# A change to a kernel

A Trainium2 kernel in Tile for eight cores. Each change is traced through the code before it is run; then its result is given, and at the end why.

## The inputs

From the reference program:

~~~python
D_MODEL = 1024
BATCH = 1
SEQ = 1024
DEPTH = 1
MEM_LEN = 256
N_MLSTM_HEADS = 4
MLSTM_HEAD_DIM = 128
MLSTM_WIDTH = N_MLSTM_HEADS * MLSTM_HEAD_DIM
CONV_WIDTH = 4
MLSTM_CHUNK = 128
N_DIFF_HEADS = 4
DIFF_QK_DIM = 64
DIFF_V_DIM = 2 * DIFF_QK_DIM
DIFF_WIDTH = N_DIFF_HEADS * DIFF_V_DIM
Q_BLOCK = 128
N_MEM_HEADS = 4
MEM_HEAD_DIM = 128
MEM_WIDTH = N_MEM_HEADS * MEM_HEAD_DIM
MIX_WIDTH = MLSTM_WIDTH + DIFF_WIDTH + MEM_WIDTH
IN_WIDTHS = (MLSTM_WIDTH, MLSTM_WIDTH, MLSTM_WIDTH,
             2 * N_DIFF_HEADS * DIFF_QK_DIM, 2 * N_DIFF_HEADS * DIFF_QK_DIM, DIFF_WIDTH, DIFF_WIDTH,
             MEM_WIDTH, MEM_WIDTH)
IN_WIDTH = 4608
NORM_EPS = 1e-6
kernel_name = 'hybrid_mlstm_diffattn_memxattn'
_first_inputs = setup_float32
_narrow_inputs = setup_float32
~~~

The reference program's inputs, by name, type and shape, before any split over the cores:

~~~text
x: bfloat16 [1, 1024, 1024]
mem: bfloat16 [1, 256, 1024]
norm_g: bfloat16 [1, 1024]
w_in: bfloat16 [1, 1024, 4608]
conv_w: bfloat16 [1, 4, 512]
conv_b: bfloat16 [1, 512]
wq_m: bfloat16 [1, 4, 128, 128]
wk_m: bfloat16 [1, 4, 128, 128]
wv_m: bfloat16 [1, 4, 128, 128]
w_if: bfloat16 [1, 1536, 8]
b_if: bfloat16 [1, 8]
mnorm_g: bfloat16 [1, 512]
skip_m: bfloat16 [1, 512]
lam_q1: bfloat16 [1, 64]
lam_k1: bfloat16 [1, 64]
lam_q2: bfloat16 [1, 64]
lam_k2: bfloat16 [1, 64]
dnorm_g: bfloat16 [1, 512]
mem_norm_g: bfloat16 [1, 1024]
w_mem_kv: bfloat16 [1, 1024, 1024]
w_out: bfloat16 [1, 1536, 1024]
final_g: bfloat16 [1024]
~~~

## The kernel

This version passes the check below. Parts that the changes do not touch are left out, as marked.

~~~python
from collections import deque
from concourse import mybir, bass
from concourse.libnrt import PhysicalAddress, get_dma_mask_from_physical, logical_to_physical_core_id
from concourse.masks import make_identity
BF = mybir.dt.bfloat16
F32 = mybir.dt.float32
ALU = mybir.AluOpType
ACTF = mybir.ActivationFunctionType
AX = mybir.AxisListType
ENG = mybir.EngineType
GROUPS = [list(range(8))]
NEG = -1.0e30
EPS = 1e-6
HF = (slice(0, 512), slice(512, 1024))
def input_shard_spec():
    return {"x": (None, ("core_a", "core_b", "hbm"), None)}
def bc(ap, shape):
    return ap.to_broadcast(shape)
class Ctx:
    pass
class Banks:
    def __init__(self, nc, ps, wsb, hT):
        self.nc, self.ps, self.wsb, self.hT, self.q = nc, ps, wsb, hT, deque()
    def bank(self, name, shape=(128, 512), dt=F32):
        return self.ps.tile(list(shape), dt, name=name, tag="b", bufs=8)
    def add(self, cost, fn):
        self.q.append((cost, fn))
    def fill(self, t):
        while self.q and t > 0:
            cost, fn = self.q.popleft()
            fn()
            t -= cost
    def projB(self, i, evac, name):
        for hf in range(2):
            box = []
            def step(k, hf=hf, box=box):
                if k == 0:
                    box.append(self.bank("%s%d" % (name, hf)))
                self.nc.tensor.matmul(box[0][:], self.wsb[:, i, k], self.hT[:, k, HF[hf]], start=(k == 0), stop=(k == 7))
            for k in range(8):
                self.add(0.263, lambda k=k, step=step: step(k))
            self.add(0, lambda hf=hf, box=box: evac(hf, box[0]))
    def projA(self, i, evac, name):
        for g in range(2):
            box = []
            def step(c, k, g=g, box=box):
                if not box:
                    box.append(self.bank("%s%d" % (name, g), (128, 4, 128)))
                t0 = (4 * g + c) * 128
                self.nc.tensor.matmul(box[0][:, c], self.hT[:, k, t0:t0 + 128], self.wsb[:, i, k],
                                      start=(k == 0), stop=(k == 7))
            for c in range(4):
                for k in range(8):
                    self.add(0.066, lambda c=c, k=k, step=step: step(c, k))
            self.add(0, lambda g=g, box=box: evac(g, box[0]))
    def silu2(self, i, th, z, name):
        def evac(h, p):
            self.nc.scalar.activation(out=th[:, HF[h]], in_=p[:], func=ACTF.Tanh, scale=0.5)
            self.nc.vector.scalar_tensor_tensor(out=z[:, HF[h]], in0=th[:, HF[h]], scalar=1.0, in1=p[:],
                                                op0=ALU.add, op1=ALU.mult)
        self.projB(i, evac, name)
def kernel(tc, ins, outs):
    nc = tc.nc
    out = outs[0]
    pid = nc.partition_id()
    SYNC_DEP = mybir.DependencyInfo(mybir.DependencyClass.Sync, mybir.DependencyReason.DATA)
# ... lines 67 to 82 stand in the diff
        hcol = head * 128
        wsb = sb([128, 5, 8, 128], BF, "wsb")
        w_in = ins["w_in"][0]
        def load_w(i):
            if i == 3:
                off = hcol + (1 - role) * 512 + 3072
            elif i == 4:
                off = hcol + 4096
            else:
                off = hcol + role * 1536 + 512 * i
            return nc.sync.dma_start(out=wsb[:, i], in_=rows(w_in[:, bass.ds(off, 128)], 8))
        load_w(0)
        wm = sb([128, 3, 128], BF, "wm")
        for j, n in enumerate(("wq_m", "wk_m", "wv_m")):
            nc.sync.dma_start(out=wm[:, j], in_=ins[n][0][bass.ds(head, 1), :, :].rearrange("o d e -> d (o e)"))
        wif = sb([128, 3, 8], BF, "wif")
        nc.sync.dma_start(out=wif[:], in_=ins["w_if"][0].rearrange("(j c) g -> c j g", c=512)[bass.ds(hcol, 128)])
        warm = sb([128, 2], F32, "warm")
        nc.vector.memset(warm[:], 1.0)
        nc.scalar.activation(out=warm[:, 0:1], in_=warm[:, 1:2], func=ACTF.Sqrt)
        ident = sb([128, 128], BF, "ident")
# ... lines 104 to 112 stand in the diff
        nc.gpsimd.affine_select(out=maskT[:], in_=maskT[:], compare_op=ALU.is_ge, fill=NEG, base=0,
                                pattern=[[1, 128]], channel_multiplier=-1)
# ... lines 115 to 162 stand in the diff
                    nc.vector.tensor_tensor(out=mine[:, sl], in0=xT[c][:],
                                            in1=bc(gT_[:, sl].unsqueeze(2), [128, 2, 128]), op=ALU.mult)
# ... lines 165 to 216 stand in the diff
                for k, hf in [(k, hf) for k in range(6) for hf in range(2)] + [(6, 0), (7, 0), (6, 1), (7, 1)]:
                    nc.tensor.matmul(xp[hf][:], wsb[:, 0, k], hT[:, k, HF[hf]], start=(k == 0), stop=(k == 7))
                nc.scalar.copy(p0[:, 4:516], xp[0][:])
                nc.vector.tensor_copy(p0[:, 516:1028], xp[1][:])
        def after_bcast(dma):
            tc.add_manual_dep(dma.ins, trig0.ins.name, SYNC_DEP, reason="queue behind gather")
            return dma
        after_bcast(load_w(1))
        w_out_sb = sb([128, 12, 1024], BF, "w_out_sb")
        fgb = sb([128, 1024], BF, "fgb")
        def load_tail(trig):
            ds = [nc.sync.dma_start(out=w_out_sb[:, 4 * i:4 * i + 4], in_=rows(ins["w_out"][0][i * 512:(i + 1) * 512, :], 4))
                  for i in (2, 0, 1)]
            ds.append(nc.sync.dma_start(out=fgb[:], in_=ins["final_g"][:].unsqueeze(0).to_broadcast([128, 1024])))
            for d in ds:
                tc.add_manual_dep(d.ins, trig.ins.name, SYNC_DEP, reason="queue order")
        yT = sb([128, 8, 128], BF, "yT")
        yall = sb([128, 8, 128], BF, "yall")
        nc.gpsimd.memset(recv[:], 0.0)
# ... lines 236 to 279 stand in the diff
                rank = arm.logical % 8
                phys = lambda r: logical_to_physical_core_id(arm.logical - rank + r, arm.node_id_4, trn_type="TRN2")
                d = phys(0)
                pa = PhysicalAddress.from_phys(d)
                if rank != 0:
                    cc.remote_dma(yy[:, rank], yo[:], remote_sem=cc.sems[0], pid=pa.pnc, routing_id=pa.rid,
                                  dma_engine_mask=get_dma_mask_from_physical(arm.pa.phys, d))
                else:
                    n = sum(bin(get_dma_mask_from_physical(phys(r), d)).count("1") for r in range(1, 8))
                    cc.wait_entry_barrier(synchronizes=[yy[:]])
                    cc.wait_inc(cc.sems[0], n, acquire=[yy[:]])
        with tc.If(pid == 0):
# ... lines 292 to 307 stand in the diff
    g.after_bcast(g.load_w(3))
    g.after_bcast(g.load_w(2))
    ones_bf = sb([128, 128], BF, "ones_bf")
    nc.gpsimd.memset(ones_bf[:], 1.0)
    onesf = sb([128, 128], F32, "onesf")
    nc.gpsimd.memset(onesf[:], 1.0)
    zf = sb([128, 128], F32, "zf")
    nc.gpsimd.memset(zf[:], 0.0)
# ... lines 316 to 329 stand in the diff
    qT = sb([128, 1024], BF, "qT")
    kT = sb([128, 1024], BF, "kT")
    scb = sb([128, 8, 128], BF, "scb")
# ... lines 333 to 336 left out
    qcT = sb([128, 1024], BF, "qcT")
# ... lines 338 to 347 left out
    def q_rows(lhs, rhs, evac, name):
        for h in range(2):
            def go(h=h):
                p = bank("%s%d" % (name, h), (128, 4, 128))
                for c in range(4):
                    mm(p[:, c], lhs(4 * h + c), rhs(4 * h + c), start=True, stop=True)
                evac(h, p)
            add(0.27, go)
    def q_cols(w, src, evac, name):
        for hf in range(2):
            def go(hf=hf):
                p = bank("%s%d" % (name, hf))
                mm(p[:], w, src[:, HF[hf]], start=True, stop=True)
                evac(hf, p)
            add(0.263, go)
    def act_copy(dst, scale=1.0):
        return lambda h, p: nc.scalar.activation(out=dst(h), in_=p[:], func=ACTF.Copy, scale=scale)
    def dve_copy(dst, scale=1.0):
        return lambda h, p: nc.vector.tensor_scalar(dst(h), p[:], scale, None, ALU.mult)
    with tc.manual_schedule(engines={ENG.PE, ENG.Activation, ENG.DVE}):
        B.projA(1, lambda h, p: nc.scalar.activation(out=tho[:, 4 * h:4 * h + 4], in_=p[:], func=ACTF.Tanh, scale=0.5), "om_ps")
        fill(0.7)
        cv = []
        for hf in range(2):
            p = bank("cv%d" % hf)
            cv.append(p)
            mm(p[:], g.prm[:], g.brow[:], start=True, stop=False)
            for j in range(4):
                mm(p[:], g.diagw[:, j], xm[:, 1 + j + hf * 512:1 + j + hf * 512 + 512], start=False, stop=(j == 3))
        for hf in range(2):
# ... lines 378 to 419 stand in the diff
                t0 = (i * 2 + c) * 128
                mm(p[:, c], qcT[:, t0:t0 + 128], kmT[:], start=True, stop=True)
            nc.vector.tensor_reduce(out=mxn[:, i * 2:i * 2 + 2], in_=p[:], axis=AX.X, op=ALU.max, negate=True)
            for c in range(2):
                nc.gpsimd.tensor_scalar(dgm[:, 2 * i + c], ident[:], mxn[:, 2 * i + c:2 * i + c + 1], 1.0, ALU.mult, ALU.mult)
# ... lines 425 to 460 stand in the diff
        nc.vector.tensor_tensor_scan(out=Lm[:], data0=zf[0:8, :], data1=uT_ps[:], initial=0.0, op0=ALU.max, op1=ALU.max)
        cmx = sb([8, 128], F32, "cmx")
        nc.vector.tensor_copy(cmx[:], bc(Lm[:, 127:128], [8, 128]))
        fill(0.8)
        cm_ps = bank("cm_ps", (128, 8))
        mm(cm_ps[:], cmx[:], identf[0:8, 0:8], start=True, stop=True)
        nc.vector.tensor_tensor_scan(out=R_[:, 1:9], data0=zf[:, 0:8], data1=cm_ps[:], initial=0.0, op0=ALU.max, op1=ALU.max)
        fill(0.35)
# ... lines 469 to 477 stand in the diff
        nc.vector.tensor_tensor(out=E[:, 1], in0=R_[:, 0:8], in1=R_[:, 1:9], op=ALU.subtract)
# ... lines 479 to 499 stand in the diff
        def kv(lo, hi):
            for c in range(lo, hi):
                mm(kvp[c // 3][:, c % 3], kn[:, c], vw[:, c], start=True, stop=True)
        def cf(c):
            k = kvp[c // 3][:, c % 3]
            if c == 0:
                nc.vector.tensor_copy(Cf[:, 0], k)
            else:
                nc.vector.scalar_tensor_tensor(out=Cf[:, c], in0=Cf[:, c - 1], scalar=dec[:, c:c + 1], in1=k,
                                               op0=ALU.mult, op1=ALU.add)
            nc.gpsimd.tensor_copy(Cb[:, c], Cf[:, c])
        def w_go(h):
            nc.vector.tensor_tensor(out=W[:, 4 * h:4 * h + 4], in0=scb[:, 4 * h:4 * h + 4], in1=D[:, 4 * h:4 * h + 4], op=ALU.mult)
        def mst_go(a, hf):
            st = bank("mst%d_%d" % (a, hf))
            mm(st[:], kmT[:, a * 128:(a + 1) * 128], qcT[:, HF[hf]], start=True, stop=False)
            mm(st[:], ones_bf[:], dgm[:].rearrange("p c t -> p (c t)")[:, HF[hf]], start=False, stop=True)
            nc.scalar.activation(out=pT[:, a, HF[hf]], in_=st[:], func=ACTF.Exp)
        def av_go(c0):
            cs = range(c0, min(c0 + 3, 8))
            n = len(cs)
            p = bank("oc%d" % c0, (128, 3, 129))
            for c in cs:
                for a in range(2):
                    mm(p[:, c - c0], pT[:, a, c * 128:(c + 1) * 128], vm[:, a], start=(a == 0), stop=(a == 1))
            nc.vector.reciprocal(rdc[:, c0:c0 + n], p[:, 0:n, 128])
            for c in cs:
                nc.scalar.activation(out=ocn[:, c], in_=p[:, c - c0, 0:128], func=ACTF.Copy, scale=rdc[:, c:c + 1])
        def oct_go():
            p = bank("ocT", (128, 8, 128), BF)
            for c in range(8):
# ... lines 531 to 558 stand in the diff
        hj = sb([128, 128], F32, "hj")
        for c0 in (0, 3, 6):
            cs = range(c0, min(c0 + 3, 8))
            n = len(cs)
            np_ = bank("np%d" % c0, (128, 3, 129))
            ip_ = bank("ip%d" % c0, (128, 3, 129))
            for c in cs:
                mm(np_[:, c - c0], W[:, c], va[:, c], start=True, stop=True)
            for c in cs:
                if c:
                    mm(ip_[:, c - c0], qT[:, c * 128:(c + 1) * 128], Cb[:, c - 1], start=True, stop=True)
            nc.scalar.copy(nd[:, c0:c0 + n], np_[:, 0:n])
            fill(1.2)
            for c in cs:
                if c:
                    nc.vector.scalar_tensor_tensor(out=nd[:, c], in0=ip_[:, c - c0], scalar=gT[:, c:c + 1], in1=nd[:, c],
                                                   op0=ALU.mult, op1=ALU.add)
# ... lines 576 to 587 left out
        nc.vector.scalar_tensor_tensor(out=hs[:, 3], in0=hs[:, 1], scalar=1.0 / 128, in1=hs[:, 3], op0=ALU.mult, op1=ALU.add)
        nc.vector.tensor_tensor(out=rd[:, 2], in0=s_, in1=s_, op=ALU.mult)
        nc.vector.scalar_tensor_tensor(out=rd[:, 2], in0=rd[:, 2], scalar=0.25, in1=hs[:, 3], op0=ALU.mult, op1=ALU.mult)
        nc.vector.tensor_scalar(rd[:, 2], rd[:, 2], 0.0, EPS, ALU.max, ALU.add)
        nc.scalar.activation(out=rd[:, 3], in_=rd[:, 2], func=ACTF.Sqrt)
        nc.gpsimd.tensor_scalar(sx[:], xcv[:], mgh[:, 1:2], 1.0, ALU.mult, ALU.mult)
        nc.vector.reciprocal(rd[:, 4], rd[:, 3])
        nc.vector.scalar_tensor_tensor(out=rd[:, 5], in0=rd[:, 4], scalar=0.5, in1=s_, op0=ALU.mult, op1=ALU.mult)
        yn = sb([128, 8, 128], BF, "yn")
        yp = [bank("yp%d" % h, (128, 4, 128), BF) for h in range(2)]
        for c in range(8):
            nc.vector.tensor_scalar(yn[:, c], ht[:, c], hs[:, 2, c:c + 1], rd[:, 5, c:c + 1], ALU.subtract, ALU.mult)
            nc.tensor.transpose(yp[c // 4][:, c % 4], yn[:, c], ident[:])
        t1 = sb([128, 1024], BF, "t1")
        yTf = yT[:].rearrange("p c t -> p (c t)")
        for hf in range(2):
# ... lines 604 to 615 stand in the diff
        nc.sync.dma_start(out=lv[:, j], in_=ins[n][:, :].to_broadcast([128, 64]))
    g.after_bcast(g.load_w(2))
    g.after_bcast(g.load_w(4))
# ... lines 619 to 622 left out
    dg = sb([128, 1], F32, "dg")
    mask = sb([128, 128], BF, "mask")
    nc.gpsimd.memset(mask[:], 0.0)
    nc.gpsimd.affine_select(out=mask[:], in_=mask[:], compare_op=ALU.is_ge, fill=NEG, base=0,
                            pattern=[[-1, 128]], channel_multiplier=1)
    va = sb([128, 8, 129], BF, "vda")
    nc.gpsimd.memset(va[:, :, 128:129], 1.0)
# ... lines 630 to 637 left out
    def S(j):
# ... lines 639 to 675 left out
    def A(j):
# ... lines 677 to 680 left out
        nc.vector.reciprocal(rdn[:, j], o[:, :, 128])
        nc.vector.tensor_scalar(rdn[:, j, 1:2], rdn[:, j, 1:2], nlam, None, ALU.mult)
        nc.scalar.activation(out=od[:, j], in_=o[:, 0, 0:128], func=ACTF.Copy, scale=rdn[:, j, 0:1])
        nc.vector.scalar_tensor_tensor(out=od[:, j], in0=o[:, 1, 0:128], scalar=rdn[:, j, 1:2], in1=od[:, j],
                                       op0=ALU.mult, op1=ALU.add)
        nc.vector.scalar_tensor_tensor(out=dj[:], in0=od[:, j], scalar=1.0, in1=od[:, j],
                                       op0=ALU.mult, op1=ALU.mult, accum_out=oss[:, 0, j:j + 1])
    g_mask = mask[:]
    with tc.manual_schedule(engines={ENG.PE, ENG.Activation, ENG.DVE}):
        for m in range(2):
            nc.vector.tensor_scalar(Q[m][half[m], :], p0[half[m], 4:1028], 0.125, None, ALU.mult)
        def k_ev(h, p):
            nc.vector.tensor_copy(K[0][half[0], HF[h]], p[half[0], :])
            nc.scalar.copy(K[1][half[1], HF[h]], p[half[1], :])
        B.projB(1, k_ev, "k_ps")
        fill(100)
        for j in range(2):
            nc.vector.tensor_tensor(out=lp[:, j], in0=lv[:, 2 * j], in1=lv[:, 2 * j + 1], op=ALU.mult)
# ... lines 699 to 705 stand in the diff
        S(1)
        fill(1.2)
        M(0)
        S(2)
        M(1)
        fill(100)
        B.silu2(4, thc, zc, "zc_ps")
        B.silu2(3, thz, zd, "zd_ps")
        for j in range(8):
            if j + 3 < 8:
                S(j + 3)
# ... lines 717 to 719 left out
            fill(0.8)
            if j:
                A(j - 1)
            fill(0.4)
        fill(100)
# ... lines 725 to 731 stand in the diff
        nc.vector.reciprocal(oss[:, 3], oss[:, 2])
        on = sb([128, 8, 128], BF, "on")
        op = [bank("op%d" % h, (128, 4, 128), BF) for h in range(2)]
        for j in range(8):
            nc.vector.tensor_scalar(on[:, j], od[:, j], oss[:, 3, j:j + 1], None, ALU.mult)
            nc.tensor.transpose(op[j // 4][:, j % 4], on[:, j], ident[:])
        yTf = yT[:].rearrange("p c t -> p (c t)")
# ... lines 739 to 741 stand in the diff
~~~

## The check

Each version is built for the chip and then run in the instruction-level simulator with its race detector on. The run must end, and the outputs must be finite and agree with the reference within bounds. A version can fail by a data race, a semaphore race, a deadlock, NaN or inf, wrong values, a read of memory that it has not written, or a refusal by the build. The simulator fills memory that was never written with NaN and refuses most reads of bytes that still belong to an earlier tile. Tile gives a tile its slot at its first write; tiles of one tag take their slots in the order in which the code first writes them, while other ready work may be reordered; a deadlock over slots is found when the kernel is built. The race detector takes semaphore waits and drains, with what follows from them, as order. Queue order serves between TensorE's matmuls and transposes, except in the row-tile case below; on another engine it does not order a compute instruction's write after an earlier compute instruction's read, whatever the distance. It also counts as data races, when nothing orders them, two engines on one PSUM bank and 32-partition quadrant, reads included; two matmuls from different row tiles of one tiling mode into one bank and quadrant; and two Pool instructions in which different Q7 cores both read or both write the same 16 partitions, the cores being counted from each operand's start partition. A wait on an engine's compute instruction covers its earlier compute instructions. Most reads of SBUF or PSUM bytes last written under another tensor's name are refused, padding included.

## Change 1, to the kernel above

~~~diff
--- before.py
+++ after.py
@@ -67,16 +67,17 @@
     def rows(ap, k):
         return ap.rearrange("(k p) c -> p k c", p=128)
     g = Ctx()
-    with tc.sbuf_pool(name="pool", bufs=1) as pool:
+    with tc.sbuf_pool(name="pool", bufs=1) as pool, tc.psum_pool(name="ps", bufs=1) as ps:
         def sb(shape, dt, name):
             return pool.tile(shape, dt, name=name)
         xs = sb([128, 1024], BF, "xs")
         nc.sync.dma_start(out=xs[:], in_=ins["x"][0])
         mem = sb([128, 2, 1024], BF, "mem")
         nc.sync.dma_start(out=mem[:], in_=ins["mem"][0].rearrange("(a p) d -> p a d", p=128))
-        prg = sb([8, 128], BF, "prg")
-        nc.scalar.dma_start(out=prg[:], in_=ins["norm_g"][0].rearrange("(k p) -> k p", p=128))
-        prm = sb([16, 128], BF, "prm")
+        prg = sb([16, 128], BF, "prg")
+        nc.scalar.dma_start(out=prg[0:8, :], in_=ins["norm_g"][0].rearrange("(k p) -> k p", p=128))
+        nc.scalar.dma_start(out=prg[8:16, :], in_=ins["mem_norm_g"][0].rearrange("(k p) -> k p", p=128))
+        prm = sb([8, 128], BF, "prm")
         nc.vector.memset(prm[:], 0.0)
         role = pid // 4
         head = pid % 4
@@ -104,9 +105,8 @@
         make_identity(nc, ident[:])
         identf = sb([128, 128], F32, "identf")
         nc.gpsimd.tensor_copy(identf[:], ident[:])
-        nc.gpsimd.dma_start(out=prm[0:8, :], in_=ins["mem_norm_g"][0].rearrange("(k p) -> k p", p=128))
-        nc.gpsimd.dma_start(out=prm[8:12, :], in_=ins["conv_w"][0][:, bass.ds(hcol, 128)])
-        for r, n in ((12, "mnorm_g"), (13, "skip_m"), (14, "dnorm_g"), (15, "conv_b")):
+        nc.gpsimd.dma_start(out=prm[0:4, :], in_=ins["conv_w"][0][:, bass.ds(hcol, 128)])
+        for r, n in ((4, "mnorm_g"), (5, "skip_m"), (6, "dnorm_g"), (7, "conv_b")):
             nc.gpsimd.dma_start(out=prm[r:r + 1, :], in_=ins[n][:, bass.ds(hcol, 128)])
         maskT = sb([128, 128], BF, "maskT")
         nc.vector.memset(maskT[:], 0.0)
@@ -115,48 +115,52 @@
         junk = sb([128, 1024], F32, "junk")
         ssa = sb([128, 4], F32, "ssa")
         xn = sb([128, 1024], BF, "xn")
-        gT_ = sb([128, 8], F32, "gT_")
+        gT_ = sb([128, 16], F32, "gT_")
         mine = sb([128, 8, 128], BF, "mine")
         hT = sb([128, 8, 1024], BF, "hT")
         hT4 = hT[:].rearrange("p k (r t) -> p k r t", t=128)
-        prmT = sb([128, 16], F32, "prmT_sb")
+        prmT = sb([128, 8], F32, "prmT_sb")
         mss = sb([128, 6], F32, "mss")
         memT = sb([128, 8, 256], BF, "memT")
         mn = [sb([128, 1024], BF, "mn%d" % a) for a in range(2)]
         wT = sb([128, 3, 128], BF, "wT")
         wg = sb([128, 2, 16], BF, "wg")
         diagw = sb([128, 4, 128], BF, "diagw")
-        brow = sb([16, 512], BF, "brow")
+        brow = sb([8, 512], BF, "brow")
         mgh = sb([128, 2], F32, "mgh")
         p0 = sb([128, 1028], BF, "p0")
         Q = [sb([128, 1024], BF, "Q%d" % m) for m in range(2)]
         K = [sb([128, 1024], BF, "K%d" % m) for m in range(2)]
         nmz = sb([128, 8, 128], BF, "nmz")
-        recv = sb([16, 1024], F32, "recv")
+        recv = sb([128, 8, 16], F32, "recv")
         ycall = sb([128, 8, 128], BF, "ycall")
         half = (slice(0, 64), slice(64, 128))
-        with tc.psum_pool(name="ps0", bufs=1) as ps0, tc.manual_schedule(engines={ENG.PE, ENG.Activation, ENG.DVE}):
-            B = Banks(nc, ps0, wsb, hT)
+        B = Banks(nc, ps, wsb, hT)
+        with tc.manual_schedule(engines={ENG.PE, ENG.Activation, ENG.DVE}):
             nc.scalar.activation(out=junk[:, 0:512], in_=xs[:, 0:512], func=ACTF.Square, accum_out=ssa[:, 0:1])
             nc.vector.scalar_tensor_tensor(out=junk[:, 512:], in0=xs[:, 512:], scalar=1.0, in1=xs[:, 512:],
                                            op0=ALU.mult, op1=ALU.mult, accum_out=ssa[:, 1:2])
             nc.vector.tensor_scalar(ssa[:, 1:2], ssa[:, 1:2], 1.0 / 1024, EPS, ALU.mult, ALU.add)
             nc.scalar.activation(out=ssa[:, 2:3], in_=ssa[:, 0:1], func=ACTF.Sqrt, scale=1.0 / 1024, bias=ssa[:, 1:2])
             nc.vector.reciprocal(ssa[:, 3:4], ssa[:, 2:3])
-            pg_ps = B.bank("pg_ps", (128, 8), BF)
-            nc.tensor.transpose(pg_ps[:], prg[:], ident[0:8, 0:8])
+            pg_ps = B.bank("pg_ps", (128, 16), BF)
+            nc.tensor.transpose(pg_ps[:], prg[:], ident[0:16, 0:16])
             nc.scalar.copy(gT_[:], pg_ps[:])
             wps = B.bank("wps")
+            def warm_pe(n):
+                for _ in range(n):
+                    nc.tensor.matmul(wps[:], ident[:], xs[:, 0:512], start=True, stop=True)
             for hf in range(2):
                 nc.vector.tensor_scalar(xn[:, HF[hf]], xs[:, HF[hf]], ssa[:, 3:4], None, ALU.mult)
-            for _ in range(4):
-                nc.tensor.matmul(wps[:], ident[:], xs[:, 0:512], start=True, stop=True)
+            warm_pe(4)
             xT = []
             for c in range(4):
                 p = B.bank("xT%d" % c, (128, 2, 128), BF)
                 for k in range(2):
                     nc.tensor.transpose(p[:, k], xn[:, (2 * c + k) * 128:(2 * c + k + 1) * 128], ident[:])
                 xT.append(p)
+            for a in range(2):
+                nc.scalar.activation(out=junk[:], in_=mem[:, a], func=ACTF.Square, accum_out=mss[:, a:a + 1])
             with tc.collective(replica_groups=GROUPS, shared_outs=[hT[:]], sems=4) as cc:
                 for c in range(4):
                     sl = slice(2 * c, 2 * c + 2)
@@ -165,52 +169,45 @@
                     inc = cc.remote_dma_broadcast_einops(hT4[:, sl], mine[:, sl], remote_sem=cc.sems[c],
                                                          repeat="R p k f -> S p k R f")
                 trig0 = cc.triggers[0]
-                pt_ps = B.bank("prmT", (128, 16), BF)
-                nc.tensor.transpose(pt_ps[:], prm[:], ident[0:16, 0:16])
-                nc.scalar.copy(prmT[:], pt_ps[:])
-                for a in range(2):
-                    nc.scalar.activation(out=junk[:], in_=mem[:, a], func=ACTF.Square, accum_out=mss[:, a:a + 1])
+                wT_ps = B.bank("wT_ps", (128, 3, 128), BF)
+                for j in range(3):
+                    nc.tensor.transpose(wT_ps[:, j], wm[:, j], ident[:])
                 nc.vector.tensor_scalar(mss[:, 0:2], mss[:, 0:2], 1.0 / 1024, EPS, ALU.mult, ALU.add)
                 nc.scalar.activation(out=mss[:, 2:4], in_=mss[:, 0:2], func=ACTF.Sqrt)
+                nc.scalar.copy(wT[:], wT_ps[:])
                 nc.scalar.activation(out=warm[:, 0:1], in_=warm[:, 1:2], func=ACTF.Tanh)
                 nc.vector.reciprocal(mss[:, 4:6], mss[:, 2:4])
                 for a in range(2):
                     nc.vector.tensor_scalar(mn[a][:], mem[:, a], mss[:, 4 + a:5 + a], None, ALU.mult)
-                for j in range(4):
-                    nc.vector.tensor_scalar(diagw[:, j], ident[:], prmT[:, 8 + j:9 + j], 0.5, ALU.mult, ALU.mult)
-                nc.vector.tensor_scalar(mgh[:], prmT[:, 12:14], 0.5, None, ALU.mult)
-                nc.vector.tensor_scalar(brow[:], bc(identf[0:16, 15:16], [16, 512]), 0.5, None, ALU.mult)
                 nc.vector.memset(wg[:], 0.0)
                 nc.vector.memset(p0[:, 0:4], 0.0)
-                for m in range(2):
-                    o = half[1 - m]
-                    nc.vector.memset(Q[m][o, :], 0.0)
-                wT_ps = B.bank("wT_ps", (128, 3, 128), BF)
-                for j in range(3):
-                    nc.tensor.transpose(wT_ps[:, j], wm[:, j], ident[:])
-                nc.scalar.copy(wT[:], wT_ps[:])
-                for _ in range(4):
-                    nc.tensor.matmul(wps[:], ident[:], xs[:, 0:512], start=True, stop=True)
+                nc.vector.tensor_scalar(brow[:], bc(identf[0:8, 7:8], [8, 512]), 0.5, None, ALU.mult)
                 wg_ps = B.bank("wg_ps", (128, 2, 8))
                 nc.tensor.matmul(wg_ps[:, 0], wT[:, 0], wif[:, 0], start=True, stop=False)
                 nc.tensor.matmul(wg_ps[:, 0], wT[:, 1], wif[:, 1], start=False, stop=True)
                 nc.tensor.matmul(wg_ps[:, 1], wT[:, 2], wif[:, 2], start=True, stop=True)
-                for j in range(2):
-                    nc.scalar.copy(wg[:, j, 0:8].rearrange("p (s a) -> p a s", a=2), wg_ps[:, j].rearrange("p (a s) -> p a s", a=2))
-                for m in range(2):
-                    o = half[1 - m]
-                    nc.gpsimd.memset(K[m][o, :], 0.0)
-                    nc.gpsimd.memset(K[m][o.start:o.start + 1, :], 1.0)
-                nc.gpsimd.memset(nmz[:], 0.0)
-                mps = []
+                warm_pe(2)
                 for a in range(2):
                     mp = B.bank("mp%d" % a, (128, 8, 128), BF)
                     for k in range(8):
                         nc.tensor.transpose(mp[:, k], mn[a][:, k * 128:(k + 1) * 128], ident[:])
                     nc.vector.tensor_tensor(out=memT[:, :, a * 128:(a + 1) * 128], in0=mp[:],
-                                            in1=bc(prmT[:, 0:8].unsqueeze(2), [128, 8, 128]), op=ALU.mult)
-                for _ in range(2):
-                    nc.tensor.matmul(wps[:], ident[:], xs[:, 0:512], start=True, stop=True)
+                                            in1=bc(gT_[:, 8:16].unsqueeze(2), [128, 8, 128]), op=ALU.mult)
+                for j in range(2):
+                    nc.scalar.copy(wg[:, j, 0:8].rearrange("p (s a) -> p a s", a=2), wg_ps[:, j].rearrange("p (a s) -> p a s", a=2))
+                pt_ps = B.bank("prmT", (128, 8), BF)
+                nc.tensor.transpose(pt_ps[:], prm[:], ident[0:8, 0:8])
+                nc.scalar.copy(prmT[:], pt_ps[:])
+                warm_pe(2)
+                for j in range(4):
+                    nc.vector.tensor_scalar(diagw[:, j], ident[:], prmT[:, j:j + 1], 0.5, ALU.mult, ALU.mult)
+                nc.vector.tensor_scalar(mgh[:], prmT[:, 4:6], 0.5, None, ALU.mult)
+                for m in range(2):
+                    o = half[1 - m]
+                    nc.gpsimd.memset(Q[m][o, :], 0.0)
+                    nc.gpsimd.memset(K[m][o, :], 0.0)
+                    nc.gpsimd.memset(K[m][o.start:o.start + 1, :], 1.0)
+                nc.gpsimd.memset(nmz[:], 0.0)
                 for c in range(4):
                     cc.wait_inc(cc.sems[c], inc, acquire=[hT4[:, 2 * c:2 * c + 2]])
                 xp = [B.bank("p0_ps%d" % hf) for hf in range(2)]
@@ -236,44 +233,52 @@
         nc.gpsimd.memset(ycall[:], 0.0)
         for n, v in list(locals().items()):
             setattr(g, n, v)
-        with tc.collective(replica_groups=GROUPS, shared_outs=[recv[:], ycall[:]], sems=2) as cc:
+        nc.gpsimd.memset(yall[:], 0.0)
+        with tc.collective(replica_groups=GROUPS, shared_outs=[recv[:], ycall[:], yall[:]], sems=4) as cc:
             g.cc = cc
+            def send_y(r):
+                cc.remote_dma_broadcast_einops(yall[:], yT[:], remote_sem=cc.sems[r], rearrange="R f S t -> S f R t")
+            def wait_y():
+                cc.wait_inc(cc.sems[1], 16, acquire=[ycall[:]])
+                cc.wait_inc(cc.sems[2], 8, acquire=[yall[:, 4:8]])
+                cc.wait_inc(cc.sems[3], 8, acquire=[yall[:, 0:4]])
+            g.send_y, g.wait_y = send_y, wait_y
             with tc.If(pid < 4) as cmp:
-                with tc.sbuf_pool(name="mpool", bufs=1) as ap, tc.psum_pool(name="mps", bufs=1) as aps:
-                    mlstm_arm(tc, nc, ins, g, ap, aps)
+                with tc.sbuf_pool(name="mpool", bufs=1) as ap:
+                    mlstm_arm(tc, nc, ins, g, ap)
             with cmp.Else():
                 cc.wait_inc(cc.sems[0], 8, acquire=[recv[:]])
-                with tc.sbuf_pool(name="dpool", bufs=1) as ap, tc.psum_pool(name="dps", bufs=1) as aps:
-                    diff_arm(tc, nc, ins, g, ap, aps)
-        with tc.collective(replica_groups=GROUPS, shared_outs=[yall[:]], sems=1) as cc:
-            inc = cc.remote_dma_broadcast_einops(yall[:], yT[:], remote_sem=cc.sems[0], rearrange="R f S t -> S f R t")
-            cc.wait_inc(cc.sems[0], inc, acquire=[yall[:]])
-        with tc.psum_pool(name="ps1", bufs=1) as ps:
-          yc = sb([128, 4, 128], BF, "yc")
-          nc.vector.tensor_tensor(out=yc[:], in0=ycall[:, 0:4], in1=ycall[:, 4:8], op=ALU.mult)
-          po = ps.tile([128, 2, 512], F32, name="po")
-          for hf in range(2):
-              nc.tensor.matmul(po[:, hf], ident[:], xs[:, hf * 512:(hf + 1) * 512], start=True, stop=False)
-          for r in range(4):
-              for hf in range(2):
-                  nc.tensor.matmul(po[:, hf], yc[:, r], w_out_sb[:, 8 + r, hf * 512:(hf + 1) * 512], start=False, stop=False)
-          for hf in range(2):
-              for r in range(8):
-                  nc.tensor.matmul(po[:, hf], yall[:, r], w_out_sb[:, r, hf * 512:(hf + 1) * 512], start=False, stop=(r == 7))
-          ss2 = sb([128, 5], F32, "ss2")
-          for hf in range(2):
-              nc.scalar.activation(out=junk[:, hf * 512:(hf + 1) * 512], in_=po[:, hf], func=ACTF.Square,
-                                   accum_out=ss2[:, hf:hf + 1])
-              if hf == 0:
-                  nc.vector.tensor_scalar(ss2[:, 2:3], ss2[:, 0:1], 1.0 / 1024, EPS, ALU.mult, ALU.add)
-          nc.scalar.activation(out=ss2[:, 3:4], in_=ss2[:, 1:2], func=ACTF.Sqrt, scale=1.0 / 1024, bias=ss2[:, 2:3])
-          nc.vector.reciprocal(ss2[:, 4:5], ss2[:, 3:4])
-          yo = sb([128, 1024], BF, "yo")
-          yo2 = sb([128, 512], BF, "yo2")
-          nc.scalar.activation(out=yo2[:], in_=po[:, 1], func=ACTF.Copy, scale=ss2[:, 4:5])
-          nc.vector.scalar_tensor_tensor(out=yo[:, 0:512], in0=po[:, 0], scalar=ss2[:, 4:5], in1=fgb[:, 0:512],
-                                         op0=ALU.mult, op1=ALU.mult)
-          nc.vector.tensor_tensor(out=yo[:, 512:], in0=yo2[:], in1=fgb[:, 512:], op=ALU.mult)
+                with tc.sbuf_pool(name="dpool", bufs=1) as ap:
+                    diff_arm(tc, nc, ins, g, ap)
+        with tc.manual_schedule(engines={ENG.PE, ENG.Activation, ENG.DVE}):
+            yc = sb([128, 4, 128], BF, "yc")
+            nc.vector.tensor_tensor(out=yc[:], in0=ycall[:, 0:4], in1=ycall[:, 4:8], op=ALU.mult)
+            po = [B.bank("po%d" % hf) for hf in range(2)]
+            for hf in range(2):
+                nc.tensor.matmul(po[hf][:], ident[:], xs[:, HF[hf]], start=True, stop=False)
+            warm_pe(4)
+            for r in range(4):
+                for hf in range(2):
+                    nc.tensor.matmul(po[hf][:], yc[:, r], w_out_sb[:, 8 + r, HF[hf]], start=False, stop=False)
+            for r in range(4, 8):
+                for hf in range(2):
+                    nc.tensor.matmul(po[hf][:], yall[:, r], w_out_sb[:, r, HF[hf]], start=False, stop=False)
+            warm_pe(4)
+            for hf in range(2):
+                for r in range(4):
+                    nc.tensor.matmul(po[hf][:], yall[:, r], w_out_sb[:, r, HF[hf]], start=False, stop=(r == 3))
+            ss2 = sb([128, 6], F32, "ss2")
+            pf = sb([128, 1024], F32, "pf")
+            nc.scalar.activation(out=junk[:, HF[0]], in_=po[0][:], func=ACTF.Square, accum_out=ss2[:, 0:1])
+            nc.vector.tensor_tensor(out=pf[:, HF[0]], in0=po[0][:], in1=fgb[:, HF[0]], op=ALU.mult)
+            nc.vector.tensor_scalar(ss2[:, 2:3], ss2[:, 0:1], 1.0 / 1024, EPS, ALU.mult, ALU.add)
+            nc.scalar.activation(out=junk[:, HF[1]], in_=po[1][:], func=ACTF.Square, accum_out=ss2[:, 1:2])
+            nc.scalar.activation(out=ss2[:, 3:4], in_=ss2[:, 1:2], func=ACTF.Sqrt, scale=1.0 / 1024, bias=ss2[:, 2:3])
+            nc.vector.tensor_tensor(out=pf[:, HF[1]], in0=po[1][:], in1=fgb[:, HF[1]], op=ALU.mult)
+            nc.vector.reciprocal(ss2[:, 4:5], ss2[:, 3:4])
+            yo = sb([128, 1024], BF, "yo")
+            nc.scalar.activation(out=yo[:, HF[0]], in_=pf[:, HF[0]], func=ACTF.Copy, scale=ss2[:, 4:5])
+            nc.vector.tensor_scalar(yo[:, HF[1]], pf[:, HF[1]], ss2[:, 4:5], None, ALU.mult)
         yy = sb([128, 8, 1024], BF, "yy")
         with tc.collective(replica_groups=GROUPS, shared_outs=[yy[:]], sems=1) as cc:
             for arm in tc.SwitchCoreId([mybir.EngineType.Pool], n=128):
@@ -292,16 +297,16 @@
             nc.scalar.dma_start(out=out[0, 0:128, :], in_=yo[:])
             nc.sync.dma_start(out=out[0, 128:512, :].rearrange("(r p) f -> p r f", p=128), in_=yy[:, 1:4])
             nc.scalar.dma_start(out=out[0, 512:1024, :].rearrange("(r p) f -> p r f", p=128), in_=yy[:, 4:8])
-def mlstm_arm(tc, nc, ins, g, pool, ps):
+def mlstm_arm(tc, nc, ins, g, pool):
     cc = g.cc
     sb = lambda shape, dt, name: pool.tile(shape, dt, name=name)
     ident, identf, maskT, wm, wg, memT, mgh = g.ident, g.identf, g.maskT, g.wm, g.wg, g.memT, g.mgh
     recv, yT, ycall, hT, xm = g.recv, g.yT, g.ycall, g.hT, g.p0
     SC = 128.0 ** -0.5
-    B = Banks(nc, ps, g.wsb, hT)
+    B = g.B
     bank, add, fill, mm = B.bank, B.add, B.fill, nc.tensor.matmul
-    bsel = sb([1, 2], BF, "bsel")
-    nc.sync.dma_start(out=bsel[:], in_=ins["b_if"][:, :].rearrange("o (a h) -> o a h", a=2)[:, :, bass.ds(g.head, 1)])
+    bsel = sb([128, 8], BF, "bsel")
+    nc.sync.dma_start(out=bsel[:], in_=ins["b_if"][:, :].to_broadcast([128, 8]))
     wkv = sb([128, 2, 8, 128], BF, "wkv")
     for j in range(2):
         g.after_bcast(nc.sync.dma_start(out=wkv[:, j], in_=g.rows(ins["w_mem_kv"][0][:, bass.ds(g.hcol + 512 * j, 128)], 8)))
@@ -316,14 +321,18 @@
     tri = sb([128, 128], F32, "tri")
     nc.gpsimd.affine_select(out=tri[:], in_=onesf[:], compare_op=ALU.is_ge, fill=0.0, base=0,
                             pattern=[[1, 128]], channel_multiplier=-1)
-    selc = sb([8, 8, 128], F32, "selc")
-    nc.gpsimd.tensor_copy(selc[:], bc(identf[0:8, 0:8].unsqueeze(2), [8, 8, 128]))
-    bself = sb([1, 8, 2], F32, "bself")
-    nc.gpsimd.tensor_copy(bself[:], bc(bsel[:].unsqueeze(1), [1, 8, 2]))
-    sel = sb([16, 2], F32, "sel")
+    selc = sb([40, 8, 128], BF, "selc")
+    nM2 = sb([40, 128], BF, "nM2")
+    nc.gpsimd.memset(selc[:], 0.0)
+    nc.gpsimd.memset(nM2[:], 0.0)
+    for r0 in (0, 32):
+        nc.gpsimd.tensor_copy(selc[r0:r0 + 8], bc(identf[r0:r0 + 8, r0:r0 + 8].unsqueeze(2), [8, 8, 128]))
+    bsend = sb([128, 8, 2], F32, "bsend")
+    nc.gpsimd.memset(bsend[:], 0.0)
+    nc.gpsimd.tensor_scalar(bsend[:, 0:4], bsel[:].rearrange("p (a s) -> p s a", a=2), 0.25, 1.0, ALU.mult, ALU.mult)
     xcv = sb([128, 1024], BF, "xcv")
     thc = sb([128, 1024], BF, "thc")
-    gsb = sb([16, 1024], F32, "gsb")
+    gsb = sb([128, 8, 16], F32, "gsb")
     kn = sb([128, 8, 128], BF, "kn")
     va = sb([128, 8, 129], BF, "va")
     nc.gpsimd.memset(va[:, :, 128:129], 1.0)
@@ -378,42 +387,27 @@
             nc.scalar.activation(out=thc[:, HF[hf]], in_=cv[hf][:], func=ACTF.Tanh)
             nc.vector.scalar_tensor_tensor(out=xcv[:, HF[hf]], in0=thc[:, HF[hf]], scalar=1.0, in1=cv[hf][:],
                                            op0=ALU.add, op1=ALU.mult)
-        fill(1.3)
-        gp = []
-        for hf in range(2):
-            p = bank("gp%d" % hf, (16, 512))
-            gp.append(p)
-            mm(p[:], wg[:, 1], xm[:, 4 + hf * 512:516 + hf * 512], start=True, stop=False)
-        for hf in range(2):
-            mm(gp[hf][:], wg[:, 0], xcv[:, HF[hf]], start=False, stop=True)
-        nc.scalar.copy(gsb[:, HF[0]], gp[0][:])
-        nc.vector.tensor_copy(gsb[:, HF[1]], gp[1][:])
-        cc.remote_dma_broadcast_einops(recv[:], gsb[:], remote_sem=cc.sems[0], rearrange="R (S a) t -> S (R a) t")
+        gp = bank("gp", (128, 8, 16))
+        for c in range(8):
+            mm(gp[:, c], xm[:, 4 + c * 128:132 + c * 128], wg[:, 1], start=True, stop=False)
+            fill(0.05 if c < 4 else 0.14)
+            mm(gp[:, c], xcv[:, c * 128:(c + 1) * 128], wg[:, 0], start=False, stop=True)
+        nc.vector.tensor_tensor(out=gsb[:].rearrange("p s (c a) -> p c s a", a=2), in0=gp[:].rearrange("p c (s a) -> p c s a", a=2),
+                                in1=bc(bsend[:].unsqueeze(1), [128, 8, 8, 2]), op=ALU.add)
+        cc.remote_dma_broadcast_einops(recv[:], gsb[:], remote_sem=cc.sems[0], rearrange="R p S f -> S p R f")
         g.load_tail(cc.triggers[-1])
-        nc.vector.tensor_reduce(out=sel[:], in_=identf[0:16, 0:16].rearrange("p (r a) -> p a r", a=2), axis=AX.X, op=ALU.add)
         om_rest = list(B.q)
         B.q.clear()
-        q_rows(lambda c: xm[:, 4 + c * 128:132 + c * 128], lambda c: wm[:, 2], dve_copy(lambda h: va[:, 4 * h:4 * h + 4, 0:128]), "v_ps")
-        q_rows(lambda c: xcv[:, c * 128:(c + 1) * 128], lambda c: wm[:, 1], act_copy(lambda h: kn[:, 4 * h:4 * h + 4], SC), "k_ps")
-        q_cols(wm[:, 0], xcv, act_copy(lambda h: qT[:, HF[h]]), "q_ps")
-        q_cols(wm[:, 1], xcv, dve_copy(lambda h: kT[:, HF[h]], SC), "kT_ps")
         def km_go():
             p = bank("km_ps", (128, 256))
             for k in range(8):
                 mm(p[:], wkv[:, 0, k], memT[:, k], start=(k == 0), stop=(k == 7))
             nc.scalar.copy(kmT[:], p[:])
-        add(1.1, km_go)
-        q_rows(lambda c: kT[:, c * 128:(c + 1) * 128], lambda c: qT[:, c * 128:(c + 1) * 128],
-               act_copy(lambda h: scb[:, 4 * h:4 * h + 4]), "sc_ps")
-        B.projB(3, act_copy(lambda h: qcT[:, HF[h]], SC), "qc_ps")
-        B.q.extend(om_rest)
         def vm_go(a):
             p = bank("vm_ps%d" % a, (128, 128))
             for k in range(8):
                 mm(p[:], memT[:, k, a * 128:(a + 1) * 128], wkv[:, 1, k], start=(k == 0), stop=(k == 7))
             nc.scalar.copy(vm[:, a, 0:128], p[:])
-        for a in range(2):
-            add(0.53, lambda a=a: vm_go(a))
         def ms_go(i):
             p = bank("ms_ps%d" % i, (128, 2, 256))
             for c in range(2):
@@ -425,36 +419,45 @@
         def zm_ev(h, p):
             nc.scalar.activation(out=thz[:, HF[h]], in_=p[:], func=ACTF.Tanh, scale=0.5)
             nc.vector.scalar_tensor_tensor(out=zm[:, HF[h]], in0=thz[:, HF[h]], scalar=1.0, in1=p[:], op0=ALU.add, op1=ALU.mult)
-        B.projB(2, zm_ev, "zm_ps")
-        fill(5.6)
+        q_rows(lambda c: xm[:, 4 + c * 128:132 + c * 128], lambda c: wm[:, 2], dve_copy(lambda h: va[:, 4 * h:4 * h + 4, 0:128]), "v_ps")
+        q_rows(lambda c: xcv[:, c * 128:(c + 1) * 128], lambda c: wm[:, 1], act_copy(lambda h: kn[:, 4 * h:4 * h + 4], SC), "k_ps")
+        q_cols(wm[:, 0], xcv, act_copy(lambda h: qT[:, HF[h]]), "q_ps")
+        q_cols(wm[:, 1], xcv, dve_copy(lambda h: kT[:, HF[h]], SC), "kT_ps")
+        add(1.1, km_go)
+        B.projB(3, act_copy(lambda h: qcT[:, HF[h]], SC), "qc_ps")
+        fill(4.6)
         cc.wait_inc(cc.sems[0], 8, acquire=[recv[:]])
-        gsc = bank("gsc")
-        gt = gsc[:, 0:16].rearrange("p (c a) -> p c a", a=2)
-        mm(gsc[:, 0:16], onesf[0:1, :], bself[:].rearrange("p c a -> p (c a)"), start=True, stop=False)
-        for c in range(8):
-            mm(gt[:, c], recv[:, c * 128:(c + 1) * 128], sel[:], start=False, stop=(c == 7))
         gw = sb([128, 10, 8], F32, "gw")
         fa, fe, fl_, lf, P_, F_, u = (gw[:, i] for i in range(7))
-        gts = sb([128, 8, 2], F32, "gts")
+        gts = sb([128, 16], F32, "gts")
         R_ = sb([128, 9], F32, "R_")
         nc.vector.memset(R_[:, 0:1], 0.0)
         nc.vector.memset(P_[:, 0:1], 0.0)
-        nc.vector.tensor_copy(gts[:], gt)
-        f_ap, i_ap = gts[:, :, 1], gts[:, :, 0]
+        nc.vector.tensor_reduce(out=gts[:], in_=recv[:, 0:4].rearrange("p r f -> p f r"), axis=AX.X, op=ALU.add)
+        gt2 = gts[:].rearrange("p (c a) -> p c a", a=2)
+        f_ap, i_ap = gt2[:, :, 1], gt2[:, :, 0]
         nc.vector.scalar_tensor_tensor(out=fa, in0=f_ap, scalar=-1.0, in1=f_ap, op0=ALU.mult, op1=ALU.max)
         nc.scalar.activation(out=fe, in_=fa, func=ACTF.Exp, scale=-1.0)
         nc.scalar.activation(out=fl_, in_=fe, func=ACTF.Ln, bias=1.0)
         nc.scalar.activation(out=warm2[:], in_=fe[:, 0:1], func=ACTF.Exp)
-        fill(2.6)
+        fill(2.0)
+        ms_go(0)
+        ms_go(1)
         nc.vector.scalar_tensor_tensor(out=lf, in0=f_ap, scalar=0.0, in1=fl_, op0=ALU.min, op1=ALU.subtract)
         nc.vector.tensor_tensor_scan(out=P_[:, 1:8], data0=onesf[:, 0:7], data1=lf[:, 0:7], initial=0.0,
                                      op0=ALU.mult, op1=ALU.add)
-        F_ps = gsc[:, 16:24]
+        F_ps = bank("F_ps", (128, 8))[:]
         mm(F_ps, tri[:], lf, start=True, stop=False)
         mm(F_ps, onesf[:], P_, start=False, stop=True)
         nc.vector.tensor_tensor(out=u, in0=i_ap, in1=F_ps, op=ALU.subtract)
         nc.vector.tensor_copy(F_, F_ps)
-        fill(0.3)
+        fill(100)
+        q_rows(lambda c: kT[:, c * 128:(c + 1) * 128], lambda c: qT[:, c * 128:(c + 1) * 128],
+               act_copy(lambda h: scb[:, 4 * h:4 * h + 4]), "sc_ps")
+        B.q.extend(om_rest)
+        for a in range(2):
+            add(0.53, lambda a=a: vm_go(a))
+        B.projB(2, zm_ev, "zm_ps")
         uT_ps = bank("uT_ps", (8, 128))
         nc.tensor.transpose(uT_ps[:], u, identf[:])
         Lm = sb([8, 128], F32, "Lm")
@@ -469,9 +472,14 @@
         rc_ps = bank("rc_ps", (8, 1))
         mm(rc_ps[:], R_[0:1, 0:8], onesf[0:1, 0:1], start=True, stop=True)
         nM = sb([8, 128], F32, "nM")
+        mbs = [bank("mb%d" % h, (128, 4, 128)) for h in range(2)]
+        for c in range(8):
+            mm(mbs[c // 4][:, c % 4], ident[:], maskT[:], start=True, stop=False)
         rc_sb = sb([8, 1], F32, "rc_sb")
         nc.vector.tensor_copy(rc_sb[:], rc_ps[:])
         nc.vector.tensor_scalar(nM[:], Lm[:], rc_sb[:], -1.0, ALU.max, ALU.mult)
+        nc.vector.tensor_copy(nM2[0:8, :], nM[:])
+        nc.vector.tensor_tensor(out=nM2[32:40, :], in0=nM[:], in1=nM2[0:8, :], op=ALU.subtract)
         E = sb([128, 4, 8], F32, "E")
         Ee = sb([128, 4, 8], F32, "Ee")
         nc.vector.tensor_tensor(out=E[:, 0], in0=u, in1=R_[:, 1:9], op=ALU.subtract)
@@ -479,21 +487,20 @@
         D = sb([128, 8, 128], BF, "D")
         W = sb([128, 8, 128], BF, "W")
         vw = sb([128, 8, 129], BF, "vw")
-        mbs = [bank("mb%d" % h, (128, 4, 128)) for h in range(2)]
+        nMt_ps = bank("nMt_ps", (128, 8))
+        nc.tensor.transpose(nMt_ps[:], nM[:], identf[0:8, 0:8])
         for c in range(8):
-            mm(mbs[c // 4][:, c % 4], ident[:], maskT[:], start=True, stop=False)
-            if c == 4:
-                nMt_ps = bank("nMt_ps", (128, 8))
-                nc.tensor.transpose(nMt_ps[:], nM[:], identf[0:8, 0:8])
-            mm(mbs[c // 4][:, c % 4], selc[:, c], nM[:], start=False, stop=True)
+            mm(mbs[c // 4][:, c % 4], selc[:, c], nM2[:], start=False, stop=True)
         nc.vector.tensor_tensor(out=E[:, 2], in0=nMt_ps[:], in1=R_[:, 0:8], op=ALU.add)
         nc.vector.tensor_tensor(out=E[:, 3], in0=nMt_ps[:], in1=F_, op=ALU.subtract)
         wR, dec, gT, floor = (Ee[:, i] for i in range(4))
         nc.scalar.activation(out=Ee[:], in_=E[:], func=ACTF.Exp)
         for c in range(8):
             nc.scalar.activation(out=D[:, c], in_=mbs[c // 4][:, c % 4], func=ACTF.Exp, bias=u[:, c:c + 1])
-        for c in range(7):
+        for c in range(3):
             nc.vector.tensor_scalar(vw[:, c], va[:, c], wR[:, c:c + 1], None, ALU.mult)
+        for c in range(3, 7):
+            nc.gpsimd.tensor_scalar(vw[:, c], va[:, c], wR[:, c:c + 1], 1.0, ALU.mult, ALU.mult)
         Cf = sb([128, 7, 129], F32, "Cf")
         Cb = sb([128, 7, 129], BF, "Cb")
         kvp = [bank("kvp%d" % i, (128, 3, 129)) for i in range(3)]
@@ -531,28 +538,25 @@
                 nc.tensor.transpose(p[:, c], ocn[:, c], ident[:])
             nc.scalar.activation(out=ycT[:], in_=p[:], func=ACTF.Copy, scale=0.5)
             cc.remote_dma_broadcast_einops(ycall[:], ycT[:], remote_sem=cc.sems[1], rearrange="R f S t -> S f R t")
-        zm_q = list(B.q)
-        B.q.clear()
-        for i in range(4):
+        kv(0, 3)
+        fill(0.5)
+        for c in range(3):
+            cf(c)
+        w_go(0)
+        fill(0.5)
+        kv(3, 7)
+        for c in range(3, 7):
+            cf(c)
+        w_go(1)
+        fill(100)
+        for i in (2, 3):
             add(0.27, lambda i=i: ms_go(i))
-        B.q.extend(zm_q)
         for hf in range(2):
             for a in range(2):
                 add(0.53, lambda a=a, hf=hf: mst_go(a, hf))
         for c0 in (0, 3, 6):
             add(0.4, lambda c0=c0: av_go(c0))
         add(0.6, oct_go)
-        fill(1.0)
-        kv(0, 3)
-        fill(0.5)
-        kv(3, 7)
-        for c in range(3):
-            cf(c)
-        w_go(0)
-        for c in range(3, 7):
-            cf(c)
-        w_go(1)
-        fill(3.0)
         nd = sb([128, 8, 129], F32, "nd")
         ht = sb([128, 8, 128], F32, "ht")
         hs = sb([128, 4, 8], F32, "hs")
@@ -604,12 +608,13 @@
             nc.vector.scalar_tensor_tensor(out=t1[:, HF[hf]], in0=yp[hf][:].rearrange("p c t -> p (c t)"), scalar=mgh[:, 0:1],
                                            in1=sx[:, HF[hf]], op0=ALU.mult, op1=ALU.add)
             nc.vector.tensor_tensor(out=yTf[:, HF[hf]], in0=t1[:, HF[hf]], in1=zm[:, HF[hf]], op=ALU.mult)
-        cc.wait_inc(cc.sems[1], 16, acquire=[ycall[:]])
-def diff_arm(tc, nc, ins, g, pool, ps):
+        g.send_y(3)
+        g.wait_y()
+def diff_arm(tc, nc, ins, g, pool):
     cc = g.cc
     sb = lambda shape, dt, name: pool.tile(shape, dt, name=name)
     ident, maskT, Q, K, half, nmz, p0, yT, ycall = g.ident, g.maskT, g.Q, g.K, g.half, g.nmz, g.p0, g.yT, g.ycall
-    B = Banks(nc, ps, g.wsb, g.hT)
+    B = g.B
     bank, add, fill, mm = B.bank, B.add, B.fill, nc.tensor.matmul
     lv = sb([128, 4, 64], BF, "lv")
     for j, n in enumerate(("lam_q1", "lam_k1", "lam_q2", "lam_k2")):
@@ -699,7 +704,7 @@
         nc.vector.tensor_reduce(out=lm[:, 0:2], in_=lp[:], axis=AX.X, op=ALU.add)
         nc.scalar.activation(out=lm[:, 0:2], in_=lm[:, 0:2], func=ACTF.Exp)
         nc.vector.tensor_scalar(lm[:, 2:3], lm[:, 1:2], lm[:, 0:1], -0.2, ALU.subtract, ALU.add)
-        nc.vector.tensor_scalar(dg[:], g.prmT[:, 14:15], 0.5 * 0.8, None, ALU.mult)
+        nc.vector.tensor_scalar(dg[:], g.prmT[:, 6:7], 0.5 * 0.8, None, ALU.mult)
         B.projA(2, lambda h, p: nc.scalar.copy(va[:, 4 * h:4 * h + 4, 0:128], p[:]), "v_ps")
         fill(0.7)
         S(0)
@@ -725,7 +730,6 @@
         A(7)
         cc.remote_dma_broadcast_einops(ycall[:], zc[:].rearrange("p (c t) -> p c t", t=128), remote_sem=cc.sems[1],
                                        rearrange="R f S t -> S f R t")
-        cc.wait_inc(cc.sems[1], 16, acquire=[ycall[:]])
         nc.scalar.activation(out=warm2[:], in_=lm[:, 0:1], func=ACTF.Sqrt)
         nc.vector.tensor_scalar(oss[:, 1], oss[:, 0], 1.0 / 128, EPS, ALU.mult, ALU.add)
         nc.scalar.activation(out=oss[:, 2], in_=oss[:, 1], func=ACTF.Sqrt)
@@ -739,3 +743,5 @@
         for hf in range(2):
             nc.vector.scalar_tensor_tensor(out=yTf[:, HF[hf]], in0=op[hf][:].rearrange("p c t -> p (c t)"),
                                            scalar=dg[:], in1=zd[:, HF[hf]], op0=ALU.mult, op1=ALU.mult)
+        g.send_y(2)
+        g.wait_y()
~~~

### Trace

1. The hunks, in order.
 - Setup: one PSUM pool `ps` for the whole kernel; `prg` becomes [16,128] with `mem_norm_g` in rows 8:16; `prm` becomes [8,128].
 - `prm` rows: conv_w in 0:4, then mnorm_g, skip_m, dnorm_g and conv_b in 4 to 7.
 - Prologue: `gT_` [128,16], `prmT` [128,8], `brow` [8,512], `recv` [128,8,16]; one `B` on tag "b" (8 slots); `warm_pe` on `wps`; reordered transposes; Q memsets move to Pool.
 - Tail: `yall` joins the collective of `recv` and `ycall` (4 semaphores), with `send_y` and `wait_y`; `po` becomes two tag "b" banks; the norm is rewritten.
 - mLSTM arm: `bsel`, `selc` [40,8,128] BF, `nM2`, `bsend`, `gsb` change; gates use one bank `gp`; the queue is reordered.
 - Mask banks `mbs`: all `maskT` matmuls are hoisted before all `selc` matmuls; part of `vw` goes to Pool; the kv order changes.
 - Diff arm: the index `prmT[:, 6:7]`, `send_y(2)`, `wait_y`.

2. Parameter rows. The transpose `pg_ps` puts norm_g in columns 0:8 and mem_norm_g in 8:16. The readers are `gT_[:, sl]` with sl at most 6:8, and `gT_[:, 8:16]`. `prmT` columns 0:4 feed `diagw`, 4:6 feed `mgh`, and 6:7 feeds `dg`. `brow` is 0.5 on row 7 only, from `identf[0:8, 7:8]`, and row 7 of `prm` is conv_b. Every index agrees.

3. Gate exchange. In `gp` (128x8x16 fp32 = 512 B per partition) each c runs start=True, then `fill`, then the start=False matmul, before the next c. The fill writes an `om_ps` bank, not `gp`. Could c=1's start clear c=0's bits? Yes, but c=0 has already received both of its products, and only bits are cleared. c=7 ends the same way.
 The bias is 0.25 in `bsend`, and the four senders' rows `recv[:, 0:4]` are summed, giving 1.0 times the bias. Columns of `wg` are (s a), matching `gp`'s `(s a)`. `gsb` lays out (c a), matching `gts`'s `(c a)`. The values hold.

4. Semaphores. `sems[0]` reaches 8 with four senders and `sems[1]` 16 with eight, so each sender contributes 2. `send_y(3)` runs on cores 0 to 3: 8 on `sems[3]`, covering `yall[:, 0:4]`. `send_y(2)` runs on cores 4 to 7: 8 on `sems[2]`, covering `yall[:, 4:8]`. Each semaphore is awaited at its full count. The memset of `yall` precedes the collective that lists it in `shared_outs`. No wait lacks increments.

5. Slots of tag "b". `wps` is written again by `warm_pe(4)` after the arms, so it holds one slot throughout and seven serve the arms. In the mLSTM arm, the om steps run by hand:
 - `fill(0.7)` runs 11 steps, four `fill(0.05)` run 4, and four `fill(0.14)` run 3 each, 27 of 32 in all. `om_ps0` therefore stays open.
 - `fill(4.6)` spends 3.232 through `km_go`, then 6 steps of `qc_ps0`. `fill(2.0)` closes that half and runs 6 steps of `qc_ps1`.
 - `ms_go(0)` and `ms_go(1)` read `qcT` columns 0:512, which the first evacuation wrote.
 - At `mbs`, `wps`, `om_ps1`, `rc_ps` and two banks are live.
 - At `kv(3, 7)` two or three kvp banks join `wps` and one queue bank.
 No cycle shows here. In the diff arm, the bodies of `S`, `M` and part of `A` are left out, so its peak cannot be counted and no finding is drawn.

6. `selc` and `nM2`. Pool memsets `selc[0:40]`, then copies into `selc[32:40]`. Partitions 32 to 39 belong to core 2 in the memset and core 0 in the copy. The Trainium skill's GPSIMD page warns that consecutive Pool instructions are not a barrier between cores. The two writes overlap in bytes under one tile, so Tile records a write-after-write dependency and generates the semaphore for it. The DVE subtract reads `nM[:]` and `nM2[0:8, :]`, both starting in quadrant 0, and writes at partition 32. Rows 8:32 are zero in both operands. The hi/lo bf16 split is sound.

7. The mask banks. `mbs[h]` has shape (128,4,128) in fp32, which is 4 x 128 x 4 = 2048 bytes: exactly one bank, with four column groups. The new code is:
 `for c in range(8): mm(mbs[c // 4][:, c % 4], ident[:], maskT[:], start=True, stop=False)`
 and later
 `for c in range(8): mm(mbs[c // 4][:, c % 4], selc[:, c], nM2[:], start=False, stop=True)`.
 Before, each c's pair closed before the next c's start. Does separating the pairs matter, given disjoint columns? The Trainium skill's PSUM page says that a `first_mm` matmul clears the written bits over the whole 2 KiB bank on the quadrants it writes, and that a later matmul without it overwrites wherever the bit is clear.

8. Bits by hand for `mbs[0]`, all four quadrants:
 - c=0 start: the bank is cleared, columns 0:128 set.
 - c=1 start: the bank is cleared, only 128:256 set.
 - c=2 start: only 256:384 set.
 - c=3 start: only 384:512 set.
 - c=0 start=False: bits clear, so `-M` overwrites the mask.
 - c=1 and c=2: the same overwrite.
 - c=3: bits set, so `-M` is added to the mask as intended.
 `mbs[1]` repeats this: c=4, 5 and 6 lose the mask, c=7 keeps it. On the chip, TensorE's program order makes this the result on every schedule.

9. Consequence. `D[:, c] = exp(mbs + u)` is meant to be zero where the key comes after the query, through NEG = -1e30. For c = 0,1,2,4,5,6 those entries become exp(u[s] - M[t]). `w_go` multiplies them by `scb`, and `mm(np_[:, c - c0], W[:, c], va[:, c], ...)` sums them, so future tokens enter both numerator and denominator. The exponents are differences of ordinary gate sums and no NaN arises from the lost mask. The dropped term is the large negative one, so the result stays finite. On the chip no error is raised for overwritten groups.

10. Remaining places. `po[0]` and `po[1]` are separate banks, each with one start; `warm_pe` writes only `wps`, so the interleaved r loops accumulate correctly. `F_ps` now has its own bank and one group. Pool's `vw` scaling uses SBUF operands only. `dgm` for chunks 4 to 7 is written by `ms_go(2)` and `ms_go(3)`, queued before `mst_go`. `pf` and `ss2` are written before they are read; `ss2[:, 2:3]` comes from the first half and is the bias when the second half's sum enters Sqrt.

11. Weighing. On the chip the lost causal mask in six of eight chunks is certain on every schedule and silent. The uncounted diff-arm slots are the only earlier possibility and rest on unprinted lines. The forecast is a run that ends with finite outputs that disagree with the reference.

Verdict before the run: it gives wrong values (chance of passing: 4 in 100).

### Result

The version deadlocked.

~~~text
concourse.bass_interp.DeadlockException: Deadlock detected!
Tile om_ps0_358 (needed by I-304, BassTileConditionalBlock from kernel.py::246) is waiting for a slot of tag 'b' of pool 'ps' (bufs=8); only 1 of that tag's slots is held (by wps_178), but this control-flow block can't start until as many are free as its body uses.
If the tiles on a line above must be live at the same time, raise bufs= for their tag or give some of them another tag.
Core 0, ins I-1485, InstTensorTensor from kernel.py::255 deadlocked waiting for instruction I-865, InstRemoteWaitInc from kernel.py::242 to complete in instruction I-1485
Core 0, ins I-1485, InstTensorTensor from kernel.py::255 deadlocked waiting for instruction I-1477, InstRemoteWaitInc from kernel.py::242 to complete in instruction I-1485
Core 0, ins I-1488, InstMatmult from kernel.py::258 deadlocked waiting for instruction I-852, InstMatmult from kernel.py::604 to start in instruction I-1488
Core 0, ins I-1488, InstMatmult from kernel.py::258 deadlocked waiting for instruction I-1467, InstMatmult from kernel.py::741 to start in instruction I-1488
Core 0, ins I-1489, InstMatmult from kernel.py::258 deadlocked waiting for instruction I-1488, InstMatmult from kernel.py::258 to start in instruction I-1489
Core 0, ins I-1490, InstMatmult from kernel.py::152 deadlocked waiting for instruction I-1489, InstMatmult from kernel.py::258 to start in instruction I-1490
Core 0, ins I-1491, InstMatmult from kernel.py::152 deadlocked waiting for instruction I-1490, InstMatmult from kernel.py::152 to start in instruction I-1491
Core 0, ins I-1492, InstMatmult from kernel.py::152 deadlocked waiting for instruction I-1491, InstMatmult from kernel.py::152 to start in instruction I-1492
Core 0, ins I-1494, InstMatmult from kernel.py::262 deadlocked waiting for instruction I-882, InstDMAC
~~~

## Why change 1 failed

Another version passed the same check. Against the failing version:

~~~diff
--- before.py
+++ after.py
@@ -147,7 +147,7 @@
             nc.tensor.transpose(pg_ps[:], prg[:], ident[0:16, 0:16])
             nc.scalar.copy(gT_[:], pg_ps[:])
             wps = B.bank("wps")
-            def warm_pe(n):
+            def warm_pe(n, wps=wps):
                 for _ in range(n):
                     nc.tensor.matmul(wps[:], ident[:], xs[:, 0:512], start=True, stop=True)
             for hf in range(2):
@@ -254,16 +254,17 @@
             yc = sb([128, 4, 128], BF, "yc")
             nc.vector.tensor_tensor(out=yc[:], in0=ycall[:, 0:4], in1=ycall[:, 4:8], op=ALU.mult)
             po = [B.bank("po%d" % hf) for hf in range(2)]
+            wps2 = B.bank("wps2")
             for hf in range(2):
                 nc.tensor.matmul(po[hf][:], ident[:], xs[:, HF[hf]], start=True, stop=False)
-            warm_pe(4)
+            warm_pe(4, wps2)
             for r in range(4):
                 for hf in range(2):
                     nc.tensor.matmul(po[hf][:], yc[:, r], w_out_sb[:, 8 + r, HF[hf]], start=False, stop=False)
             for r in range(4, 8):
                 for hf in range(2):
                     nc.tensor.matmul(po[hf][:], yall[:, r], w_out_sb[:, r, HF[hf]], start=False, stop=False)
-            warm_pe(4)
+            warm_pe(4, wps2)
             for hf in range(2):
                 for r in range(4):
                     nc.tensor.matmul(po[hf][:], yall[:, r], w_out_sb[:, r, HF[hf]], start=False, stop=(r == 3))
@@ -473,8 +474,8 @@
         mm(rc_ps[:], R_[0:1, 0:8], onesf[0:1, 0:1], start=True, stop=True)
         nM = sb([8, 128], F32, "nM")
         mbs = [bank("mb%d" % h, (128, 4, 128)) for h in range(2)]
-        for c in range(8):
-            mm(mbs[c // 4][:, c % 4], ident[:], maskT[:], start=True, stop=False)
+        for h in range(2):
+            mm(mbs[h][:], ident[:], bc(maskT[:].unsqueeze(1), [128, 4, 128]), start=True, stop=False)
         rc_sb = sb([8, 1], F32, "rc_sb")
         nc.vector.tensor_copy(rc_sb[:], rc_ps[:])
         nc.vector.tensor_scalar(nM[:], Lm[:], rc_sb[:], -1.0, ALU.max, ALU.mult)
@@ -490,7 +491,7 @@
         nMt_ps = bank("nMt_ps", (128, 8))
         nc.tensor.transpose(nMt_ps[:], nM[:], identf[0:8, 0:8])
         for c in range(8):
-            mm(mbs[c // 4][:, c % 4], selc[:, c], nM2[:], start=False, stop=True)
+            mm(mbs[c // 4][:, c % 4], selc[:, c], nM2[:], start=False, stop=(c % 4 == 3))
         nc.vector.tensor_tensor(out=E[:, 2], in0=nMt_ps[:], in1=R_[:, 0:8], op=ALU.add)
         nc.vector.tensor_tensor(out=E[:, 3], in0=nMt_ps[:], in1=F_, op=ALU.subtract)
         wR, dec, gT, floor = (Ee[:, i] for i in range(4))
~~~

The build deadlocks over the slots of tag "b" in the pool `ps`. Change 1 replaces the separate pools `ps0`, `mps`, `dps` and `ps1` with one pool and one `B`, where `bank` asks for `tag="b", bufs=8`. The prologue makes `wps = B.bank("wps")`, and the tail calls `warm_pe(4)` twice, after the `tc.If(pid < 4)`, writing the same tile. So `wps` must stay live across the whole conditional.

The message states the rule: a control-flow block cannot start until as many slots of the tag are free as its body uses. It reports a single slot held, by `wps_178`, so seven of eight are free. The refusal means that the body is charged with all eight; the mLSTM arm alone first writes far more than eight tag "b" tiles. The block waits for `wps` to be released, and `wps` cannot be released before tail matmuls that come after the block. The later I-1485 and I-1488 lines are instructions after the block waiting on ones inside it.

The repair's first two hunks cure this. `warm_pe` takes `wps` as a default, and the tail passes a new `wps2`, first written after the arms. The prologue tile then has its last use before the conditional, and all eight slots can be free.

On a chip. The build stops while the instructions are being ordered, so no program exists and nothing reaches a chip.

The trace in hindsight. Step 5 saw the decisive fact and drew the wrong conclusion: "it holds one slot throughout and seven serve the arms". It assumed that an arm takes slots tile by tile as its code runs, counted live banks at chosen points, and closed with "No cycle shows here". That the block must be admitted as a whole was never tested.

The printed code has `bufs=8`, arms inside one `tc.If`, tiles in the arm such as `cv0`, `cv1`, `gp` and the `v_ps`, `k_ps`, `q_ps` pairs, well past eight, and a prologue tile written again in the tail. Step 11 then put the slot risk in the diff arm's unprinted bodies, while the hold was in printed lines.

Steps 7 to 9 name a second fault that follows from the PSUM page of the Trainium skill: the repeated `start=True` clears the written bits of earlier columns in `mbs`. Its effect was not run, since the build stopped first. The passing version does not have it: one start matmul per bank writes the mask over all four column groups.

To carry over. When separate PSUM pools are merged into one tag that an If body uses to its full `bufs`, look for any tile of that tag written before the conditional, not used in its body and used again after it; as the message puts it, the block can't start until as many are free as its body uses.
